# A change to a kernel

A Trainium2 kernel in raw Bass. Each change is traced through the code before it is run; then its result is given, and at the end why.

## The inputs

From the reference program:

~~~python
D_MODEL = 1024
BATCH = 1
SEQ = 512
DEPTH = 2
DEC_BATCH = 8
DEC_SEQ = 8
PAST_LEN = 1024
PAGE_SIZE = 128
N_A_LAYERS = DEPTH // 2
N_B_LAYERS = DEPTH - N_A_LAYERS
D_FF = 2816
CONV_WIDTH = 31
CONV_INNER = D_MODEL
GROUPS = ((128, 1), (512, 4), (2048, 16))
N_GROUPS = 3
HEADS_PER_GROUP = 8
HEAD_DIM = 64
ATTN_WIDTH = HEADS_PER_GROUP * HEAD_DIM
Q_WIDTH = N_GROUPS * ATTN_WIDTH
KV_WIDTH = N_GROUPS * 2 * ATTN_WIDTH
N_BUCKETS = 32
MAX_DISTANCE = 2048
QBLOCK = 128
EPS = 1e-6
NEG_INF = -1e30
kernel_name = "yoco_conformer_dilated_attn_step"
_drawn_inputs = setup_inputs
def setup_inputs(seed: int = 0) -> dict:
    key = jax.random.key(seed)
    ks = jax.random.split(key, 24)
    def nrm(k, shape, scale):
        return jax.random.normal(k, shape, jnp.float32) * scale
    def buf(w):
        return min(w, PAST_LEN)
    kvshape = (2, HEADS_PER_GROUP, HEAD_DIM)
    return {
        "x_prompt": nrm(ks[0], (BATCH, SEQ, D_MODEL), 1.0),
        "x_sample": nrm(ks[1], (DEC_BATCH, DEC_SEQ, D_MODEL), 1.0),
        "state_conv": nrm(ks[2], (N_A_LAYERS, DEC_BATCH, CONV_WIDTH - 1, CONV_INNER), 0.5),
        "cache_kv_w128": nrm(ks[3], (DEC_BATCH, buf(GROUPS[0][0])) + kvshape, 1.0),
        "cache_kv_w512": nrm(ks[4], (DEC_BATCH, buf(GROUPS[1][0])) + kvshape, 1.0),
        "cache_kv_w2048": nrm(ks[5], (DEC_BATCH, buf(GROUPS[2][0])) + kvshape, 1.0),
        "norms": 1.0 + nrm(ks[6], (DEPTH, 3, D_MODEL), 0.02),
        "ffn_w_in": nrm(ks[7], (DEPTH, 2, D_MODEL, 2 * D_FF), D_MODEL ** -0.5),
        "ffn_w_out": nrm(ks[8], (DEPTH, 2, D_FF, D_MODEL), D_FF ** -0.5),
        "conv_w_pw1": nrm(ks[9], (N_A_LAYERS, D_MODEL, 2 * CONV_INNER), D_MODEL ** -0.5),
        "conv_b_pw1": nrm(ks[10], (N_A_LAYERS, 2 * CONV_INNER), 0.02),
        "conv_w_dw": nrm(ks[11], (N_A_LAYERS, CONV_WIDTH, CONV_INNER), CONV_WIDTH ** -0.5),
        "conv_b_dw": nrm(ks[12], (N_A_LAYERS, CONV_INNER), 0.02),
        "conv_ln_g": 1.0 + nrm(ks[13], (N_A_LAYERS, CONV_INNER), 0.02),
        "conv_ln_b": nrm(ks[14], (N_A_LAYERS, CONV_INNER), 0.02),
        "conv_w_pw2": nrm(ks[15], (N_A_LAYERS, CONV_INNER, D_MODEL), CONV_INNER ** -0.5),
        "conv_b_pw2": nrm(ks[16], (N_A_LAYERS, D_MODEL), 0.02),
        "norm_kv": 1.0 + nrm(ks[17], (D_MODEL,), 0.02),
        "w_kv": nrm(ks[18], (D_MODEL, KV_WIDTH), D_MODEL ** -0.5),
        "attn_w_q": nrm(ks[19], (N_B_LAYERS, D_MODEL, Q_WIDTH), D_MODEL ** -0.5),
        "attn_w_o": nrm(ks[20], (N_B_LAYERS, ATTN_WIDTH, D_MODEL), ATTN_WIDTH ** -0.5),
        "rel_bias": nrm(ks[21], (N_BUCKETS, N_GROUPS * HEADS_PER_GROUP), 0.5),
        "norm_final": 1.0 + nrm(ks[22], (D_MODEL,), 0.02),
    }
def setup_inputs(seed=0):
    import zlib
    import numpy as np
    out = dict(_drawn_inputs(seed))
    spreads = {}
    factors = {'conv_ln_g': 4.029,
     'conv_ln_b': 4.637,
     'conv_b_pw2': 2.859,
     'norm_kv': 8.162,
     'norm_final': 8.045}
    for name, (base, spread) in spreads.items():
        noise = np.random.default_rng([zlib.crc32(name.encode()), seed]).standard_normal(out[name].shape)
        drawn = base * np.exp(spread * noise) if base else spread * noise
        out[name] = __import__('jax').numpy.asarray(drawn.astype(out[name].dtype))
    for name, factor in factors.items():
        out[name] = (out[name] * factor).astype(out[name].dtype)
    return out
~~~

## The kernel

This version passes the check below. Parts that the changes do not touch are left out, as marked.

~~~python
import concourse.bass as bass
from concourse import mybir
import numpy as np
f32, f32r = mybir.dt.float32, mybir.dt.float32r
ALU, ACT, AX = mybir.AluOpType, mybir.ActivationFunctionType, mybir.AxisListType
P = 128
D, FF, SEQ, NB, NT = 1024, 2816, 512, 8, 8
SMP = NB * NT
TOK = SEQ + SMP
HALF = TOK // 2
KD, KF = D // P, FF // P
CW = 31
# ... lines 13 to 15 left out
HEADS, HD, AW = 8, 64, 512
# ... lines 17 to 21 left out
TT = 5
# ... lines 23 to 26 left out
R_LEN = R0_LEN + 2 * R1_LEN
# ... lines 28 to 91 left out
def bias_onehots():
    one = np.zeros((33, R_LEN), np.float32)
    def put(col, ok, dist):
        one[np.where(ok, bucket(np.where(ok, dist, 0)), 32), col] = 1.0
# ... lines 96 to 119 left out
    rows = np.zeros((NT, P), np.float32)
# ... lines 121 to 125 left out
UNITS = 3 * NB
T_BANK, O_BANK = 5, 4
def prompt_unit(i):
    return divmod(i // 3 * 2 + i % 3, 4) if i % 3 < 2 else None
def sample_unit(i):
    return i // 3 if i % 3 == 2 else None
def sample_keys_of(s):
    e, x = divmod(s + 1, 3)
    return (e, x) if e < NB else None
def prompt_keys_of(s):
    j, g = divmod(s + 3, 6)
    return (j, g) if 0 < j < PAIRS and g < 3 else None
def turn_table():
    order = [(("kp", 0, g), "act") for g in range(3)]
    for s in range(-1, UNITS + 3):
# ... lines 141 to 147 left out
            order.append((("o", sample_unit(s - 3)), "dve"))
        if 0 <= s - 2 < UNITS:
            order += [(("p", s - 2, x), "act" if x == 1 else "dve") for x in range(3)]
    count, place = dict(act=0, dve=0), {}
    for q, (what, engine) in enumerate(order):
        count[engine] += 1
# ... lines 154 to 160 stand in the diff
    def mark(self, instruction):
        instruction.then_inc(self.sem, 1)
        self.n += 1
    def wait(self, back=0):
        at = self.n - back
        self.engine.wait_ge(self.sem, at if self.i is None else self.i * self.per + at)
    def loop(self, i, per):
        self.i, self.per, self.start = i, per, self.n
# ... lines 169 to 171 left out
def trunk_program(nc, I, O):
    sb0 = (nc.sbuf_usable_end - nc.sbuf_bytes_remaining + 63) // 64 * 64
    at = [sb0]
    def place(name, shape, dt=f32):
        t = nc.alloc_sbuf_tensor_at(name, shape, dt, offset=at[0])
        at[0] += (int(np.prod(shape[1:])) * 4 + 31) // 32 * 32
        return t
    xT = place("xT", [P, KD, 2, HALF])
    hH = place("hH", [P, KD, 2, HALF], f32r)
    hL = place("hL", [P, KD, 2, HALF], f32r)
# ... lines 182 to 184 left out
    rstd = place("rstd", [P, 2, HALF])
    par = place("par", [P, KD, NPAR])
    ident = place("ident", [P, P])
    ones = place("ones", [P, P])
    ta_at = at[0]
    ta = place("ta", [P, 2, HALF])
    tb = place("tb", [P, 2, HALF])
    eps = place("eps", [P, 1])
    rstdT = place("rstdT", [P, 8])
    keep = at[0]
    at[0] = rstd_at
    hSa = place("hSa", [P, 4, P], f32r)
    at[0] = ta_at
    junk = place("junk", [P, D])
    at[0] = ta_at
    hSb = place("hSb", [P, 4, P], f32r)
    at[0] = keep
# ... lines 202 to 205 left out
        at[0] = A0
# ... lines 207 to 210 left out
    at[0] = w_at
    wst = place("wst", [P, 4, 8 * P])
    at[0] = w_at + 10 * BLK * 4
    wHL = place("wHL", [P, 2, 2, 8 * P], f32r)
    wH, wL = wHL[:, :, 0, :], wHL[:, :, 1, :]
    at[0] = w_at + 4 * BLK * 4
    hlA = place("hlA", [P, 3, 2, BLK], f32r)
    at[0] = w_at + 4 * BLK * 4
    oWA = place("oWA", [P, 2 * NU * P], f32r)
    RAW = 10
    at[0] = w_at + RAW * BLK * 4
    raws = place("raws", [P, 3, 4 * BLK])
# ... lines 223 to 228 stand in the diff
    at[0] = A0 + 12 * BLK * 4
    tE = place("tE", [P, 3, KD // 2, 2, HALF], f32r)
    C0_ = at[0]
    actH, actL = place("actH", [P, NU, 2, HALF], f32r), place("actL", [P, NU, 2, HALF], f32r)
    assert at[0] <= A_END
    at[0] = C0_ + (2 * NU - 2) * TOK * 4
    diag = place("diag", [P, TT, P])
    assert at[0] <= A_END
    at[0] = sb0 + KD * TOK * 4
    tM = place("tM", [P, 4, KD // 2, 2, HALF], f32r)
    assert at[0] <= w_at
    def terms(skip, many, some):
        at[0] = C0_ + skip
        got = place(f"hM{many}{skip}", [P, many, 4, HALF]), place(f"hW{some}{skip}", [P, some, 4, HALF])
        assert at[0] <= A_END
        return got
    at[0] = C0_
    xr, parR = place("xr", [P, TT, D]), place("parR", [NPAR, D])
# ... lines 247 to 249 left out
    stR, ucat, cT, un, wR, wQ, id32 = region(
        ("stR", [120, 2, D]), ("ucat", [P, KD, UW]), ("cT", [P, KD, 2, HALF]),
        ("un", [P, KD, SMP]), ("wR", [P, NQ, KD, NS]), ("wQ", [P, 4, KD, NS]), ("id32", [P, 32]))
    c_at = A_END // 32 * 32 - 2 * KD * TOK * 4
    assert at[0] <= c_at
    at[0] = c_at
    cH, cL = place("cH", [P, KD, 2, HALF], f32r), place("cL", [P, KD, 2, HALF], f32r)
    at[0] = c_at
    uV, dW = place("uV", [P, 2, 4, VW]), place("dW", [P, 2, 4, NS, 32])
    assert at[0] <= c_at + 2 * KD * TOK * 4
    at[0] = A0
    cst = place("cst", [SMP, 2, D])
    at[0] = A0 + 2 * D * 4
    Rsb, sbias0 = place("Rsb", [24, R_LEN]), place("sbias0", [P, SC])
    at[0] = sb0 + KD * TOK * 4
# ... lines 265 to 277 left out
    at[0] = C0_
# ... lines 279 to 282 left out
    at[0] = A0 + (12 * 4 * P + 12 * SMP + 12 * 32 + 2 * 9 * AW) * 4
# ... lines 284 to 289 left out
    at[0] = H0
# ... lines 291 to 301 left out
    kn, vn = new_rows(ta), (new_rows(tb), new_rows(rstd))
    at[0] = H0
    yg, yst = place("yg", [P, KD, 2, HALF]), place("yst", [P, TT, D])
    assert at[0] <= w_at + 4 * BLK * 4
    ps = nc.alloc_psum_tensor("ps", [P, 8, 512], f32)
    def pair(p):
        return ps[:, 2 * p:2 * p + 2, 0:HALF]
    def tile(t, k):
        return t[:, k] if isinstance(k, int) else t[:, bass.ds(k, 1)].rearrange("p o a b -> p (o a) b")
    def tokens(t, k=None):
        return (t[:] if k is None else tile(t, k)).rearrange("p a b -> p (a b)")
# ... lines 313 to 320 left out
        return kk * P + (r if kk > 3 else 0)
    rvec = nc.dram_tensor("rvec", (24, R_LEN), f32, kind="Internal").ap()
    sbd = nc.dram_tensor("sbd", (P, SC), f32, kind="Internal").ap()
    kvs = nc.dram_tensor("kvs", (TOK, 6 * AW), f32, kind="Internal").ap()
    kvs3 = kvs.rearrange("t (g x) -> (t g) x", g=3)
    names = """par_in norms_in gain_t gain_ready xa_copied xs_t x_in0 x_in1 bias_in st_in rvec_out sbd_out sbias_in kv_out0 kv_out1 kv_copy cache_copy
# ... lines 327 to 333 stand in the diff
        b_in0 b_in1 t_mm t_act t_dve s_mm sm_ready p_ready dn_ready pn_ready pv_mm o_evac kc_in0 kc_in1 kc_in2
        vc_in0 vc_in1 yg_ready yt y_low y_high y_inv dve_self act_self pool_self""".split()
    S = {n: nc.alloc_semaphore(n) for n in names}
    w_in = [nc.alloc_semaphore(f"w_in{s}") for s in range(4)]
    HB, hn = {}, 0
    for name, k in (("pw1", 8), ("pw2", 8), ("kv", 8), ("q", 8), ("wo", 8)):
        HB[name] = hn
        hn += k
    XV = dict(ffn0_in=0, ffn0=1, pw1=2, ffn1_in=3, ffn1=4, kv=5, ffn2_in=5, ffn2=6, q=7, ffn3_in=8, ffn3=9, final=10)
    SQ = dict(pw1=1, ffn1_in=2, kv=3, ffn2_in=3, q=4, ffn3_in=5, final=6)
    GAIN = dict(ffn0_in=NORM, pw1=NORM + 1, ffn1_in=NORM + 2, kv=NORM_KV, ffn2_in=NORM + 3, q=NORM + 4,
                ffn3_in=NORM + 5, final=NORM_F)
    AFTER = ("pw1", "kv", "q", "final")
    ROUND = dict(ffn0_in=1, pw1=2, ffn1_in=3, ffn2_in=4, q=5, ffn3_in=6)
# ... lines 348 to 354 left out
    def parts(what, n, g, u, x):
        r = slot_row(n, g, u)
        if what[0] == "A":
            a, b = {"A1": (0, 1), "A2": (1, 3), "A3": (0, 3)}[what]
# ... lines 359 to 392 left out
    def _(sp):
        xp = I["x_prompt"][0].rearrange("(k p) n -> p k n", p=P)
        xs = I["x_sample"].rearrange("b t n -> (b t) n")
        def x_half(h):
            cols = slice(h * (D // 2), (h + 1) * (D // 2))
            sp.dma_start(xr[:, 0:4, cols], xp[:, :, cols]).then_inc(S[f"x_in{h}"], 16)
            sp.dma_start(xr[0:SMP, 4, cols], xs[:, cols]).then_inc(S[f"x_in{h}"], 16)
# ... lines 400 to 435 left out
        def after_units(n, ph):
            sp.wait_ge(S["f_ready"], split_no(n, 1, "SB", NU - 1))
# ... lines 438 to 548 left out
        for c in range(4, 12):
# ... lines 550 to 552 left out
            elif c < 8:
                if c == 7:
                    sp.wait_ge(S["std_ready"], ROUND["q"])
# ... lines 556 to 588 left out
        sp.wait_ge(S["sm_ready"], UNITS)
        stream("wo")
        sp.wait_ge(S["pv_mm"], UNITS)
# ... lines 592 to 596 left out
        for t in range(TT):
# ... lines 598 to 601 left out
            else:
                sp.dma_start(O["y_sample"].rearrange("b t n -> (b t) n"), yst[0:SMP, t, :]).then_inc(S["y_out"], 16)
        sp.wait_ge(S["y_out"], 16 * TT)
    @block.gpsimd
    def _(pool):
# ... lines 607 to 609 left out
        nc.gpsimd.affine_select(out=ident[:], in_=ident[:], compare_op=ALU.not_equal, fill=1.0, base=0,
                                pattern=[[-1, P]], channel_multiplier=1).then_inc(S["ident_ready"], 1)
        def squares(ph):
            n = SQ[ph] - 1
            for k in range(1, KD - (ph == "final")):
                pool.wait_ge(S["sq_in"], KD * n + k + 1)
                if k > 1:
                    pool.wait_ge(S["sq_added"], (KD - 2) * n + k - 1)
                nc.gpsimd.tensor_tensor(tokens(tb), tokens(tb), tokens(ta), ALU.add
                                        ).then_inc(S["sq_added" if k < KD - 1 else "sq_ready"], 1)
# ... lines 620 to 685 left out
        squares("ffn1_in")
        shift_cache(2, range(4, 8), "ffn1", 14, 35)
        squares("kv")
        for n in range(6):
# ... lines 690 to 693 left out
            pool.dma_start(kvs[SEQ:TOK, cols], kvst[0:SMP, n % 2, 4, :]).then_inc(out, 16)
        pool.wait_ge(S["kv_out0"], 16 * 6)
        pool.wait_ge(S["kv_out1"], 16 * 6)
        for g in range(3):
# ... lines 698 to 701 left out
            pool.dma_start(O[f"kv{g}_sample"][:, CACHE[g] - NT:].rearrange("b t v h d -> b t (v h d)"),
                           kvs[SEQ:TOK, cols].rearrange("(b t) n -> b t n", t=NT)).then_inc(S["kv_copy"], 16)
        shift_cache(1, ph="ffn2", start=7, every=17)
        squares("q")
        for i in range(UNITS):
            if prompt_unit(i):
                t, n = probabilities(i)
                pool.wait_ge(S["dn_ready"], i + 1)
# ... lines 710 to 716 stand in the diff
        me = Steps(act, S["act_self"])
        def split_high(c, s, size):
            if size is None:
                return
            if isinstance(c, int) and c < 2:
# ... lines 722 to 725 left out
            nc.scalar.copy(wH[:, s % 2, 0:size], wst[:, s, 0:size]).then_inc(S["w_h"], 1)
        def gain_high(ph, k):
            act.wait_ge(S["x_ready"], KD * XV[ph] + k + 1)
            g = column(k, GAIN[ph])
            if ph == "final":
                nc.scalar.mul(tokens(yg, k), tokens(xT, k), g).then_inc(S["yg_ready"], 1)
            else:
                nc.scalar.mul(tokens(hH, k), tokens(xT, k), g).then_inc(S["h_h"], 1)
        def square(ph, k):
            n = SQ[ph] - 1
            act.wait_ge(S["x_ready"], KD * XV[ph] + k + 1)
            if k > 1:
                act.wait_ge(S["sq_added"], (KD - 2) * n + k - 1)
            nc.scalar.activation(ta[:] if k else tb[:], xT[:, k], ACT.Square).then_inc(S["sq_in"], 1)
        def std(ph):
            act.wait_ge(S["ss_done"], SUMS[ph])
            nc.scalar.activation(rstd[:], pair(1), ACT.Sqrt, scale=1.0 / D, bias=eps[:, 0:1]
                                 ).then_inc(S["std_ready"], 1)
        def roots(n):
            if n == 0:
                me.wait()
                nc.scalar.activation(rstdT[:, 0:TT], rstdT[:, 0:TT], ACT.Sqrt, scale=1.0 / D, bias=eps[:, 0:1]
# ... lines 748 to 754 stand in the diff
                act.wait_ge(S["inv_done"], ROOT[n])
            act.wait_ge(S["t_ready"], term_no(n, KD // 2 - 1, 3))
            for t in range(4):
                nc.scalar.mul(diag[:, t], ident[:], rstdT[:, t:t + 1])
            nc.scalar.mul(diag[0:SMP, 4, 0:SMP], ident[0:SMP, 0:SMP], rstdT[0:SMP, 4:5]).then_inc(S["diag_ready"], 1)
        def scales_out(n, sample):
            act.wait_ge(S["bc_mm"], 2 * n + sample + 1)
            if sample:
                nc.scalar.copy(tokens(rstd)[:, SEQ:TOK], ps[:, 4, 0:SMP]).then_inc(S["std_ready"], 1)
            else:
                nc.scalar.copy(tokens(rstd)[:, 0:SEQ], ps[:, 4, :]).then_inc(S["bc_out"], 1)
        def std_tokens(ph):
            act.wait_ge(S["ssT_done"], ROUNDT[ph])
            nc.scalar.activation(rstdT[:, 0:TT], ps[:, 6, 0:TT], ACT.Sqrt, scale=1.0 / D, bias=eps[:, 0:1]
                                 ).then_inc(S["stdT_ready"], 1)
        def term_high(n, p, k):
            hM, hW = TERMS[n]
            m, w = p % hM.shape[1], p % hW.shape[1]
            ph = f"ffn{n}_in"
            act.wait_ge(S["x_ready"], KD * XV[ph] + 2 * p + k + 1)
            if k == 0 and p >= hW.shape[1]:
                act.wait_ge(S["t_ready"], term_no(n, p - hW.shape[1], 2))
            if k == 1 and p >= hM.shape[1]:
                act.wait_ge(S["t_ready"], term_no(n, p - hM.shape[1], 3))
            o = hW[:, w, 0:4:3] if k == 0 else hM[:, m, 0:3:2]
            nc.scalar.mul(o, xT[:, 2 * p + k], column(2 * p + k, GAIN[ph])).then_inc(S["t_x"], 1)
        def term_split_high(n, p, x):
            act.wait_ge(S["t_sum"], 3 * (KD // 2) * n + 3 * p + x)
            o, a = term_parts(n, p, x, 0)
            nc.scalar.copy(o, a).then_inc(S["t_h"], 1)
        def unit_high(n, g, what, u):
# ... lines 786 to 794 left out
            else:
                act.wait_ge(S["sums"], 3 * (unit_no(n, g, u) - 1) + (2 if what == "SA" else 3))
            o, a = parts(what, n, g, u, 0)
            nc.scalar.copy(o, a).then_inc(S["f_h"], 1)
        def out_high(n, g, m):
# ... lines 800 to 810 left out
            nc.scalar.copy(o, a).then_inc(S["f_h"], 1)
        def units_start(n, g, kinds=None):
            for what in kinds or KINDS[g]:
                unit_high(n, g, what, 0)
        def units(n, g):
            def silu(u):
                act.wait_ge(S["silu_in"], unit_no(n, g, u))
                nc.scalar.activation(ta[:], ta[:], ACT.Silu).then_inc(S["silu_done"], 1)
            def act_high(u):
                act.wait_ge(S["act_in"], unit_no(n, g, u))
                nc.scalar.copy(actH[:, u], tb[:]).then_inc(S["act_h"], 1)
            for u in range(NU):
# ... lines 823 to 832 left out
                nc.scalar.copy(cs[:, 0], ps[:, P_BANK["P1"], 0:HALF]).then_inc(S["p1_copied"], 1)
# ... lines 834 to 877 left out
        for row, name in ((B_DW, "conv_b_dw"), (LN_G, "conv_ln_g"), (LN_B, "conv_ln_b"), (B_PW2, "conv_b_pw2")):
# ... lines 879 to 893 left out
        def x_tile(k):
            act.wait_ge(S["x_t"], k + 1)
            nc.scalar.copy(tokens(xT, k)[:, 0:SEQ], ps[:, X_BANK[k], :]).then_inc(S["xa_copied"], 1)
# ... lines 897 to 918 left out
        def conv_out(n):
# ... lines 920 to 922 left out
            nc.scalar.activation(o[:, SEQ:TOK], ps[:, 1, 0:SMP], ACT.Identity, bias=b).then_inc(S["cp_ready"], 1)
        for ct in range(KD):
# ... lines 925 to 928 left out
            nc.scalar.activation(tb[:], tb[:], ACT.Sigmoid, bias=column(ct, B_PW1 + 1)).then_inc(S["glu_done"], 1)
            if ct > CD:
                conv_out(ct - 1 - CD)
        for n in range(4):
            rows = 30 if n < 2 else SMP
# ... lines 934 to 937 left out
        for k in range(KD):
# ... lines 939 to 941 left out
            nc.scalar.activation((ta, tb)[k % 2][:], cT[:, k], ACT.Square).then_inc(S["csq_ready"], 1)
# ... lines 943 to 949 left out
        for k in range(KD):
            act.wait_ge(S["ln_in"], k + 1)
            me.mark(nc.scalar.activation(cT[:, k], cT[:, k], ACT.Silu, scale=par[:, k:k + 1, LN_G],
                                         bias=par[:, k:k + 1, LN_B]))
            me.wait()
            nc.scalar.copy(cH[:, k], cT[:, k]).then_inc(S["h_h"], 1)
# ... lines 956 to 983 left out
        act.wait_ge(S["sq_ready"], SQ["kv"])
        for x in range(2):
            for src, c in ((hH, 0), (hL, SMP)):
                nx = nc.scalar.copy(hS[x][:, :, c:c + SMP], src[:, 4 * x:4 * x + 4, 1, HALF - SMP:HALF].bitcast(f32))
            nx.then_inc(S["hs_ready"], 1)
        for n in range(6):
            for s in range(4):
# ... lines 991 to 996 left out
                if s == 3:
# ... lines 998 to 1001 left out
                    nc.scalar.mul(kvst[0:SMP, n % 2, 4, :], ps[SMP:P, 4, :], rstdT[SMP:P, 4:5]).then_inc(S["kv_low"], 1)
# ... lines 1003 to 1021 left out
        def keys_sample(e, x, j):
# ... lines 1023 to 1025 left out
            nc.scalar.copy(kTs[:, j, a:a + n], turned(("ks", e, x, j))[:, 0:n]).then_inc(S["t_act"], 1)
# ... lines 1027 to 1039 left out
        for s in range(-1, UNITS + 3):
            if 0 <= s - 1 < UNITS:
# ... lines 1042 to 1049 left out
            if 0 <= s - 2 < UNITS:
                q, _, _ = TURN["p", s - 2, 1]
                act.wait_ge(S["t_mm"], q + 1)
                nc.scalar.copy(pT[:, 4:8, :].rearrange("p x n -> p (x n)"), turned(("p", s - 2, 1))
                               ).then_inc(S["t_act"], 1)
        act.wait_ge(S["pv_mm"], UNITS - 1)
        split_high(CB["wo"], 0, SIZE["wo"])
        act.wait_ge(S["o_evac"], UNITS - 1)
        for k in range(PAIRS):
            nc.scalar.copy(oH[:, k, 0], oT[:, k, 0]).then_inc(S["h_h"], 1)
        act.wait_ge(S["t_dve"], TURN["o", NB - 1][2])
        act.wait_ge(S["o_evac"], UNITS)
# ... lines 1062 to 1083 stand in the diff
            r = P if t < 4 else SMP
            if t == 0:
                act.wait_ge(S["y_inv"], 1)
            act.wait_ge(S["yt"], t + 1)
            nc.scalar.mul(yst[0:r, t, D // 2:D], ps[0:r, 2 * (t % 4) + 1, :], rstdT[0:r, t:t + 1]
                          ).then_inc(S["y_high"], 1)
    @block.vector
    def _(dve):
# ... lines 1092 to 1098 left out
        def gain_low(ph, k):
# ... lines 1100 to 1102 left out
            nc.vector.scalar_tensor_tensor(tile(hL, k), tile(xT, k), column(k, GAIN[ph]), tile(hH, k).bitcast(f32),
# ... lines 1104 to 1108 left out
        def invert_std(ph):
            dve.wait_ge(S["std_ready"], ROUND[ph])
            me.mark(nc.vector.reciprocal(rstd[:], rstd[:]))
            me.wait()
        def residual(ph, m, chunk, p, scale):
# ... lines 1114 to 1122 left out
            nx.then_inc(S["x_ready"], 1)
# ... lines 1124 to 1152 left out
        def sums_1_3(n, g, u):
            slot, count = LOAD[n, g, u]
            if u:
                dve.wait_ge(S["f_ready"], split_no(n, g, "SB", u - 1))
            elif g:
                dve.wait_ge(S["f_ready"], split_no(n, 0, "SB", NU - 1))
# ... lines 1159 to 1177 left out
        def units_start(n, g, kinds=None):
            for what in kinds or KINDS[g]:
                unit_low(n, g, what, 0)
        def units(n, g):
            B = P_BANK
            def sums_of_first(u):
# ... lines 1184 to 1186 left out
                nc.vector.tensor_tensor(cs[:, 1:3], ps[:, B["P6"]:B["P2"] + 1, 0:HALF],
                                        cs[:, 0:1].broadcast_to([P, 2, HALF]), ALU.add).then_inc(S["c11_out"], 1)
            def sums_of_second(u):
# ... lines 1190 to 1192 left out
                nc.vector.tensor_tensor(cs[:, 4:6], ps[:, B["P7"]:B["P5"] + 1, 0:HALF],
                                        cs[:, 1:2].broadcast_to([P, 2, HALF]), ALU.add).then_inc(S["u34_out"], 1)
            def up_sums(u):
                dve.wait_ge(S["f_mm"], product_no(n, g, "P4", u))
                dve.wait_ge(S["u34_out"], unit_no(n, g, u))
                nc.vector.tensor_tensor(tb[:, ::-1], ps[:, B["P5"]:B["P4"] + 1, 0:HALF],
                                        cs[:, 4:5].broadcast_to([P, 2, HALF]), ALU.add).then_inc(S["c22_out"], 1)
# ... lines 1200 to 1205 left out
            def gate_scale(u):
                dve.wait_ge(S["c12_out"], unit_no(n, g, u))
                if u == 0 and g == 0:
                    dve.wait_ge(S["std_ready"], ROUND[f"ffn{n}_in"])
                nc.vector.tensor_tensor(ta[:], cs[:, 2:4], rstd[:], ALU.mult).then_inc(S["silu_in"], 1)
            def gated(u):
                dve.wait_ge(S["c22_out"], unit_no(n, g, u))
                dve.wait_ge(S["silu_done"], unit_no(n, g, u))
                nc.vector.tensor_tensor(tb[:], ta[:], tb[:], ALU.mult).then_inc(S["act_in"], 1)
            def act_low(u):
                dve.wait_ge(S["act_h"], unit_no(n, g, u))
                nc.vector.tensor_tensor(actL[:, u], tb[:], actH[:, u].bitcast(f32), ALU.subtract
                                        ).then_inc(S["act_ready"], 1)
            for u in range(NU):
# ... lines 1220 to 1229 left out
                elif g == 0:
                    if n in ROOT:
                        dve.wait_ge(S["root_done"], ROOT[n])
                        nc.vector.reciprocal(rstdT[:, 0:TT], rstdT[:, 0:TT]).then_inc(S["inv_done"], 1)
# ... lines 1234 to 1269 left out
        def outputs(n, g):
            for m in range(KD):
# ... lines 1272 to 1277 left out
                if m >= 2:
                    dve.wait_ge(S["x_ready"], KD * XV[f"ffn{n}" if g == 0 else AFTER[n]] + m - 1)
# ... lines 1280 to 1285 left out
                nc.vector.tensor_tensor(xT[:, m], xT[:, m], px[m % 2], ALU.add).then_inc(S["x_ready"], 1)
# ... lines 1287 to 1297 left out
        nc.vector.memset(eps[:], EPS).then_inc(S["consts_ready"], 1)
# ... lines 1299 to 1301 left out
        def sample_part(g):
# ... lines 1303 to 1306 left out
            nc.vector.tensor_copy(o, ps[:, XS_BANK[g], 0:2 * SMP].rearrange("p (k n) -> p k n", k=2)
                                  ).then_inc(S["x_ready"], 2)
# ... lines 1309 to 1345 left out
        nc.vector.reduce_sum(id32[:], ident[:].rearrange("p (q i) -> p i q", q=NQ), AX.X).then_inc(S["wr_ready"], 1)
# ... lines 1347 to 1355 left out
        def taps(n):
            for x in range(done[0], min(done[0] + n, CD * CW)):
# ... lines 1358 to 1360 left out
                cs = c[:, SEQ:TOK].rearrange("p (b t) -> p b t", b=NB)
# ... lines 1362 to 1375 left out
        for ct in range(KD):
            size = NEXT_SIZE["pw1"] if ct == KD - 1 else SIZE["pw1"]
            for v in range(2):
# ... lines 1379 to 1383 left out
                nc.vector.tensor_tensor((ta, tb)[v][:], pair(2 + v), rstd[:], ALU.mult).then_inc(S["evac"], 1)
# ... lines 1385 to 1392 left out
            nc.vector.scalar_tensor_tensor(
                us[:, ct, :, 30:30 + NT], a[:, SEQ:TOK].rearrange("p (b t) -> p b t", b=NB), w,
                g[:, SEQ:TOK].rearrange("p (b t) -> p b t", b=NB), ALU.add, ALU.mult).then_inc(S["u_ready"], 1)
# ... lines 1396 to 1429 left out
        for n in range(6):
            for s in range(4):
                c = 4 * n + s + 2
                if n == 0 and s == 2:
                    dve.wait_ge(S["stdT_ready"], 1)
                    nc.vector.reciprocal(rstdT[:, 0:TT], rstdT[:, 0:TT]).then_inc(S["kv_evac"], 5)
# ... lines 1436 to 1438 left out
                if s == 3:
# ... lines 1440 to 1445 left out
                    dve.wait_ge(S["kv_low"], n + 1)
                    nc.vector.scalar_tensor_tensor(kvst[0:SMP, n % 2, 4, :], ps[0:SMP, 4, :], rstdT[0:SMP, 4:5],
                                                   kvst[0:SMP, n % 2, 4, :], ALU.mult, ALU.add).then_inc(S["kv_evac"], 1)
# ... lines 1449 to 1498 left out
        def values_out(i):
            dve.wait_ge(S["pv_mm"], i + 1)
            if prompt_unit(i):
                j, r = prompt_unit(i)
                o = tokens(oT, j)[:, 0:SEQ].rearrange("p (a r) -> p r a", r=4)
                nc.vector.tensor_copy(o[:, r, ::-1], ps[:, O_BANK, 0:P]).then_inc(S["o_evac"], 1)
            else:
                nc.vector.tensor_scalar(oSs[:], ps[:, O_BANK, 0:P], inv[:, i, 0:1], None, ALU.mult
                                        ).then_inc(S["o_evac"], 1)
# ... lines 1508 to 1534 left out
        for s in range(-1, UNITS + 3):
# ... lines 1536 to 1551 left out
            if 0 <= s - 1 < UNITS:
# ... lines 1553 to 1555 left out
            if 0 <= s - 2 < UNITS:
# ... lines 1557 to 1562 left out
        for m in range(KD + 2):
            if m < KD:
                residual("wo", m, CB["wo"] + m // 2, WO_PAIR[m], 1.0)
# ... lines 1566 to 1568 left out
            if 1 <= m <= KD:
                term_sums(3, *divmod(m - 1, 2))
            if m >= 2:
                p, k = divmod(m - 2, 2)
                for x in ((1,), (2, 3))[k]:
# ... lines 1574 to 1581 stand in the diff
        dve.wait_ge(S["sq_added"], (KD - 2) * n + KD - 2)
        nc.vector.tensor_tensor(tb[:], tb[:], ta[:], ALU.add).then_inc(S["sq_ready"], 1)
        dve.wait_ge(S["stdT_ready"], 2)
        nc.vector.reciprocal(rstdT[:, 0:TT], rstdT[:, 0:TT]).then_inc(S["y_inv"], 1)
        dve.wait_ge(S["y_inv"], 1)
        for t in range(TT):
            r = P if t < 4 else SMP
            dve.wait_ge(S["yt"], t + 1)
            nc.vector.tensor_scalar(yst[0:r, t, 0:D // 2], ps[0:r, 2 * (t % 4), :], rstdT[0:r, t:t + 1], None, ALU.mult
                                    ).then_inc(S["y_low"], 1)
    @block.tensor
    def _(pe):
# ... lines 1594 to 1599 left out
        def halves(p):
            return [ps[:, 2 * p + t, 0:HALF] for t in range(2)]
        def square_sum(bank=2):
            for t in range(2):
                nx = nc.tensor.matmul(ps[:, bank + t, 0:HALF], ones[:], tb[:, t, :], start=True, stop=True)
            return nx
        def square_sum_tokens(bank=6):
            t_ = tokens(tb)
# ... lines 1608 to 1611 left out
        def in_phase(ph):
            n, cb, mb = CHUNKS[ph] // 4, CB[ph], MB[ph]
            def body(i, first):
                if first:
                    pe.wait_ge(S["px_ready"], out_no(2, 1, KD - 2))
                for s in range(4):
                    pe.wait_ge(S["w_ready"], i * 4 + (cb + s + 1))
                    pe.wait_ge(S["evac"], i * 4 + (mb + s + 1))
                    if first and s == 3:
                        pe.wait_ge(S["std_ready"], ROUND[ph])
# ... lines 1622 to 1627 left out
                    if first and s == 0:
                        pe.wait_ge(S["sq_ready"], SQ[ph])
                        square_sum().then_inc(S["ss_done"], 1)
# ... lines 1631 to 1633 left out
        WEIGHTS = {**{x: (hlA[:, q, 0], hlA[:, q, 1]) for q, x in enumerate(("P1", "P4", "P2"))},
                   **{x: (hlS[:, q, 0], hlS[:, q, 1]) for q, x in enumerate(("P6", "P7", "P5", "P3"))}}
        TERM = {"P1": tE[:, 0], "P5": tE[:, 1], "P6": tE[:, 2], "P2": tM[:, 0], "P7": tM[:, 1], "P3": tM[:, 2],
                "P4": tM[:, 3]}
        def quarter(what, p):
            out = ps[:, P_BANK[what], 0:HALF]
# ... lines 1640 to 1646 left out
        def product(what):
            for p in range(KD // 2):
                quarter(what, p)
        def parameters():
            pe.wait_ge(S["par_in"], 16 * 8)
            for k in range(KD):
# ... lines 1653 to 1658 stand in the diff
                if p == 0:
                    pe.wait_ge(S["f_ready"], split_no(n, 0, {"P1": "A1", "P2": "A2", "P4": "A2", "P6": "SA", "P7": "SA",
                                                             "P5": "SB", "P3": "SB"}[what], 0))
                pe.wait_ge(S["t_ready"], term_no(n, p, {"P1": 1, "P5": 1, "P6": 2}.get(what, 3)))
                quarter(what, p)
            if n == 2:
# ... lines 1665 to 1673 left out
            else:
                if n == 0:
                    pe.wait_ge(S["x_ready"], KD)
                    pe.wait_ge(S["gain_ready"], 1)
                for p in range(3):
                    for what in ("P1", "P6", "P2"):
                        part(what, p)
                    if p == 0:
# ... lines 1682 to 1688 stand in the diff
                    parameters()
                pe.wait_ge(S["x_ready"], x + KD)
# ... lines 1691 to 1696 stand in the diff
            if n == 0:
                pe.wait_ge(S["par_ready"], 1)
            nc.tensor.matmul(ps[:, 4, :], ones[:], diag[:, 0:4].rearrange("p a b -> p (a b)"), start=True, stop=True
                             ).then_inc(S["bc_mm"], 1)
        def units(n, g):
# ... lines 1702 to 1705 left out
            else:
                ready("A1", 0)
                pe.wait_ge(S["px_ready"], out_no(n, 0, KD - 2))
                product("P1")
                ready("A2", 0)
# ... lines 1711 to 1713 left out
                ready("SB", 0)
# ... lines 1715 to 1718 left out
            def cycle(i, u):
# ... lines 1720 to 1722 left out
                pe.wait_ge(S["f_ready"], at(split_no(n, g, "A1" if u == 1 else "A3", u), 3))
                pe.wait_ge(S["p1_copied"], at(before, 1))
                product("P1")
                if u == 1:
                    if g == 0:
                        pe.wait_ge(S["bc_out"], n + 1)
                        nc.tensor.matmul(ps[:, 4, 0:SMP], ones[0:SMP, :], diag[0:SMP, 4, 0:SMP], start=True, stop=True
                                         ).then_inc(S["bc_mm"], 1)
# ... lines 1731 to 1735 left out
                pe.wait_ge(S["f_ready"], at(split_no(n, g, "SA", u), 3))
                product("P6")
                product("P7")
                pe.wait_ge(S["f_ready"], at(split_no(n, g, "SB", u), 3))
# ... lines 1740 to 1747 left out
        def outputs(n, g):
            pe.wait_ge(S["u34_out"], unit_no(n, g, NU - 1))
            def body(i, first):
                for m in range(2):
                    pe.wait_ge(S["f_ready"], i * 2 + split_no(n, g, "out", m))
                    if not first:
                        pe.wait_ge(S["x_ready"], i * 2 + (KD * XV[f"ffn{n}" if g == 0 else AFTER[n]] + m - 1))
                    for k in range(NU):
                        if first and m == 0 and k in (0, NU - 1):
                            pe.wait_ge(S["act_ready"], unit_no(n, g, NU - 2 if k == 0 else NU - 1))
# ... lines 1758 to 1768 left out
        pe.wait_ge(S["ident_ready"], 1)
# ... lines 1770 to 1775 left out
        for k in range(KD):
# ... lines 1777 to 1780 left out
            elif k == 7:
                pe.wait_ge(S["x_ready"], 4)
# ... lines 1783 to 1807 left out
        def convolve(n):
# ... lines 1809 to 1820 left out
            for k in range(NS):
                for g in range(4):
                    x = uV[:, s, g, 30 + SEQ:30 + SEQ + NB * (30 + NT) - 2]
                    x = bass.AP(x.tensor, x.offset + 4 * k, [list(x.ap[0]), [30 + NT, NB], [1, NT]])
                    nx = nc.tensor.matmul(ps[32 * g:32 * g + 32, 1, 0:SMP].rearrange("p (b t) -> p b t", b=NB),
                                          dW[:, s, g, k, :], x, start=k == 0, stop=k == NS - 1,
                                          tile_position=(0, 32 * g))
# ... lines 1828 to 1839 left out
        for c in range(16):
# ... lines 1841 to 1850 left out
            if c == 0:
                pe.wait_ge(S["sq_ready"], SQ["pw1"])
                square_sum().then_inc(S["ss_done"], 1)
            if c in (1, 2):
                state_tiles(c - 1)
            if c % 2 and (c - 3) // 2 >= CD:
                convolve((c - 3) // 2 - CD)
                if (c - 3) // 2 > CD:
                    if (c - 3) // 2 == CD + 1:
                        pe.wait_ge(S["std_ready"], ROUND["pw1"])
# ... lines 1861 to 1920 left out
        for m in range(2, KD):
            pe.wait_ge(S["w_ready"], CB["pw2"] + m + 1)
            pe.wait_ge(S["x_ready"], KD * XV["ffn1_in"] + m - 1)
# ... lines 1924 to 1928 left out
        def kv_columns(n, first):
            for s in range(4):
# ... lines 1931 to 1933 left out
                for t in range(TT):
                    if s == 0 and not first:
                        pe.wait_ge(S["kv_evac"], n * 5 + (t + 1))
                    if t == 4 and first and s % 2 == 0:
                        pe.wait_ge(S["hs_ready"], s // 2 + 1)
# ... lines 1939 to 1951 left out
                if first and s == 1:
                    pe.wait_ge(S["sq_ready"], SQ["kv"])
                    square_sum_tokens().then_inc(S["ssT_done"], 1)
# ... lines 1955 to 2032 left out
        def values(i):
            pe.wait_ge(S["t_act"], TURN["p", i, 1][2])
            pe.wait_ge(S["t_dve"], TURN["p", i, 2][2])
            if i:
                pe.wait_ge(S["o_evac"], i)
            if prompt_unit(i):
# ... lines 2039 to 2041 left out
                for kk in range(6):
                    for h in range(2):
                        q = slice(HD * h, HD * (h + 1))
                        nx = nc.tensor.matmul(ps[q, O_BANK, 0:P], vin[j % 2][:, kk if kk < 4 else 4 * (kk - 3) + r, q],
                                              pT[:, 6 * h + kk, :], start=kk == 0, stop=kk == 5,
                                              tile_position=(0, HD * h))
# ... lines 2048 to 2058 left out
        def sample_out(i):
            out = bank_for(("o", sample_unit(i)))
            pe.wait_ge(S["o_evac"], i + 1)
            nc.tensor.transpose(out[:, 0:P], oSs[:], ident[:]).then_inc(S["t_mm"], 1)
# ... lines 2063 to 2065 left out
        for s in range(-1, UNITS + 3):
# ... lines 2067 to 2081 left out
            if 0 <= s - 2 < UNITS:
                for x in range(3):
                    turn(s - 2, x)
        def wo_half(m, t):
            for k in range(PAIRS):
                if m == 0:
                    pe.wait_ge(S["h_ready"], HB["wo"] + PAIRS * t + k + 1)
                cols = slice(k * 2 * P + m % 2 * P, k * 2 * P + m % 2 * P + P)
                out, wh, wl = ps[:, 2 * WO_PAIR[m] + t, 0:HALF], wH[:, m // 2 % 2, cols], wL[:, m // 2 % 2, cols]
                nc.tensor.matmul(out, wh, oH[:, k, t, :], start=k == 0, stop=False)
                nc.tensor.matmul(out, wh, oL[:, k, t, :], start=False, stop=False)
# ... lines 2093 to 2109 stand in the diff
            r = P if t < 4 else SMP
            return nc.tensor.transpose(ps[0:r, 2 * (t % 4) + k // 4, k % 4 * P:(k % 4 + 1) * P],
                                       ygf[:, k, t * P:t * P + r], ident[:])
        pe.wait_ge(S["yg_ready"], KD - 1)
        for t in range(2):
            for k in range(KD - 1):
                turn_out(t, k)
        pe.wait_ge(S["sq_ready"], SQ["final"])
        square_sum_tokens().then_inc(S["ssT_done"], 1)
# ... lines 2119 to 2121 left out
        for t in range(2, TT):
            if t == 3:
                pe.wait_ge(S["stdT_ready"], 2)
            elif t == 4:
# ... lines 2126 to 2131 left out
_OUTS = (("y_prompt", (1, SEQ, D)), ("y_sample", (NB, NT, D)), ("conv_prompt", (1, 1, CW - 1, D)),
         ("conv_sample", (1, NB, CW - 1, D)), ("kv0_prompt", (1, 128, 2, HEADS, HD)),
# ... lines 2134 to 2148 left out
~~~

## The check

Each version is built for the chip and then run in the instruction-level simulator with its race detector on. The run must end, and the outputs must be finite and agree with the reference within bounds. A version can fail by a data race, a semaphore race, a deadlock, NaN or inf, wrong values, a read of memory that it has not written, or a refusal by the build. The simulator fills memory that was never written with NaN and refuses most reads of bytes that still belong to an earlier tile.

## Change 1, to the kernel above

~~~diff
--- before.py
+++ after.py
@@ -154,7 +154,7 @@
         place[what] = (q, engine, count[engine])
     return [what for what, _ in order], place
 TURNS, TURN = turn_table()
-WO_PAIR = (2, 0, 3, 1, 2, 3, 0, 1)
+WO_PAIR = (0, 1, 3, 0, 1, 3, 0, 1)
 class Steps:
     def __init__(self, engine, sem):
         self.engine, self.sem, self.n, self.i, self.per = engine, sem, 0, None, 0
@@ -223,6 +223,7 @@
     hlS, cs = region(("hlS", [P, 4, 2, BLK], f32r), ("cs", [P, 6, HALF]))
     assert at[0] <= A0 + 12 * BLK * 4
     px = (cs[:, 0:2], cs[:, 2:4])
+    sum_rows = cs[0:64, 4:6].rearrange("p a b -> p (a b)")[:, 0:TOK - 2 * P]
     at[0] = A0
     oWB = place("oWB", [P, 2 * NU * P], f32r)
     oW = (oWA, oWB)
@@ -327,7 +328,7 @@
         state_copy conv_out y_out w_h w_ready pe_chunk wo_even evac x_ready h_h h_ready
         f_in0 f_in1 f_in2 sums f_h f_ready f_mm fo_mm t_x t_sum t_h t_ready p1_copied c11_out u34_out c22_out
         c12_out silu_in px_ready
-        sq_in sq_added sq_ready ss_done std_ready ssT_done stdT_ready silu_done act_in act_h act_ready kv_low hs_ready root_done inv_done diag_ready bc_mm bc_out ident_ready
+        sq_in sq_added sq_ready ss_done std_ready ssT_done stdT_ready silu_done act_in act_h act_ready kv_low hs_ready row_out root_done inv_done diag_ready bc_mm bc_out ident_ready
         consts_ready par_t par_ready x_t b_mm b_ev sel_ready glu_done st_t st_ready u_ready u_t u_ev
         c_ready mu_mm cc_ready csq_ready var_mm lnstd_ready ln_in kv_evac wr_ready wq_in taps_ready uv_in0 uv_in1 uv_gp0 uv_gp1
         conv_mm cp_ready un_ready q_ready k_in v_in0 v_in1
@@ -710,7 +711,6 @@
                 for h in range(2):
                     nx = nc.gpsimd.tensor_scalar(t[:, h, 0:n], t[:, h, 0:n], inv[:, i, h:h + 1], 1.0, ALU.mult, ALU.mult)
                 nx.then_inc(S["pn_ready"], 1)
-        squares("ffn3_in")
         squares("final")
     @block.scalar
     def _(act):
@@ -748,7 +748,8 @@
                                      ).then_inc(S["root_done"], 1)
                 return
             act.wait_ge(S["ss_done"], SUMS[f"ffn{n}"])
-            nc.scalar.activation(rstdT[:, 0:TT], ps[:, 4, 0:TT], ACT.Sqrt, scale=1.0 / D, bias=eps[:, 0:1]
+            a = HALF + SMP // 2 if n == 3 else 0
+            nc.scalar.activation(rstdT[:, 0:TT], ps[:, 4, a:a + TT], ACT.Sqrt, scale=1.0 / D, bias=eps[:, 0:1]
                                  ).then_inc(S["root_done"], 1)
         def scales(n):
             if n in ROOT:
@@ -1062,22 +1063,30 @@
         for k in range(PAIRS):
             nc.scalar.copy(oH[:, k, 1], oT[:, k, 1]).then_inc(S["h_h"], 1)
         split_high(CB["wo"] + 1, 1, SIZE["wo"])
+        units_start(3, 0, ("SA", "SB"))
+        def square_for_pe(k):
+            n = SQ["ffn3_in"] - 1
+            if k > 1:
+                act.wait_ge(S["sq_added"], (KD - 2) * n + k - 1)
+            nc.scalar.activation((tb, ta)[k % 2][:], xT[:, k], ACT.Square).then_inc(S["sq_in"], 1)
         for m in range(KD + 1):
             if m < KD:
                 if m % 2:
                     c = m // 2 + 2
                     split_high(CB["wo"] + c, c % 4, SIZE["wo"] if c < 4 else NEXT_SIZE["wo"])
                 term_high(3, *divmod(m, 2))
-                square("ffn3_in", m)
+                square_for_pe(m)
             if m:
                 p, k = divmod(m - 1, 2)
                 for x in ((1,), (2, 3))[k]:
                     term_split_high(3, p, x)
-            if m == 0:
-                units_start(3, 0, ("SA", "SB"))
-            elif m == 6:
+            if m == 4:
                 act.wait_ge(S["w_ready"], CB["wo"] + CHUNKS["wo"])
-                units_start(3, 0, ("A1", "A2"))
+                units_start(3, 0, ("A1",))
+            elif m == 5:
+                units_start(3, 0, ("A2",))
+        act.wait_ge(S["sq_ready"], SQ["ffn3_in"])
+        nc.scalar.copy(sum_rows, ps[0:64, 4, 0:TOK - 2 * P]).then_inc(S["row_out"], 1)
         feed_forward(3)
         std_tokens("final")
         for t in range(TT):
@@ -1574,8 +1583,10 @@
                     term_split_low(3, p, x)
             if m == 0:
                 units_start(3, 0, ("SA", "SB"))
-            elif m == 7:
-                units_start(3, 0, ("A1", "A2"))
+            elif m == 5:
+                units_start(3, 0, ("A1",))
+            elif m == 6:
+                units_start(3, 0, ("A2",))
         feed_forward(3)
         n = SQ["final"] - 1
         dve.wait_ge(S["sq_in"], KD * n + KD)
@@ -1653,6 +1664,29 @@
                 nx = nc.tensor.transpose(ps[:, 4, k * NPAR:(k + 1) * NPAR], parR[:, k * P:(k + 1) * P],
                                          ident[0:NPAR, 0:NPAR])
             nx.then_inc(S["par_t"], 1)
+        def add_square(k):
+            n, t = SQ["ffn3_in"] - 1, tokens((tb, ta)[k % 2])
+            pe.wait_ge(S["sq_in"], KD * n + k + 1)
+            for g, (a, b) in enumerate(((0, 2 * P), (2 * P, TOK))):
+                nx = nc.tensor.matmul(ps[32 * g:32 * g + 32, 4, 0:b - a], ones[:, 0:32], t[:, a:b], start=k == 0,
+                                      stop=k == KD - 1, tile_position=(0, 32 * g))
+            if k < KD - 2:
+                nx.then_inc(S["sq_added"], 1)
+            elif k == KD - 1:
+                nx.then_inc(S["sq_ready"], 1)
+        def turn_sums():
+            a = HALF + SMP // 2
+            pe.wait_ge(S["row_out"], 1)
+            for t in range(2):
+                nc.tensor.matmul(ps[:, 4, a + t:a + t + 1], sum_rows[0:32, t * P:(t + 1) * P], ident[0:32, 0:1],
+                                 start=True, stop=True, tile_position=(0, 0))
+            for t in range(2):
+                nc.tensor.matmul(ps[:, 4, a + 2 + t:a + 3 + t], sum_rows[32:64, t * P:(t + 1) * P], ident[32:64, 32:33],
+                                 start=True, stop=True, tile_position=(32, 0))
+            for q in range(2):
+                nx = nc.tensor.matmul(ps[SMP * q:SMP * q + SMP, 4, a + 4:a + 5], sum_rows[32:64, 2 * P:2 * P + SMP],
+                                      ident[32:64, 32:33], start=True, stop=True, tile_position=(32, SMP * q))
+            nx.then_inc(S["ss_done"], 1)
         def first_unit(n):
             x = KD * XV[f"ffn{n}_in"]
             def part(what, p):
@@ -1682,7 +1716,10 @@
                         pe.wait_ge(S["x_ready"], x + KD - 1)
                     for what in ("P7", "P5"):
                         part(what, p)
-                if n:
+                if n == 3:
+                    add_square(KD - 2)
+                    add_square(KD - 1)
+                elif n:
                     pe.wait_ge(S["sq_ready"], SQ[f"ffn{n}_in"])
                     square_sum_tokens(4).then_inc(S["ss_done"], 1)
                 else:
@@ -1691,6 +1728,8 @@
                 for p in range(3):
                     for what in ("P4", "P3"):
                         part(what, p)
+                if n == 3:
+                    turn_sums()
                 for what in FIRST[0]:
                     part(what, 3)
             pe.wait_ge(S["diag_ready"], n + 1)
@@ -2093,17 +2132,18 @@
                 nx = nc.tensor.matmul(out, wl, oH[:, k, t, :], start=False, stop=k == PAIRS - 1)
             return nx
         pe.wait_ge(S["w_ready"], CB["wo"] + 1)
-        pe.wait_ge(S["o_evac"], UNITS)
         wo_half(0, 0)
         wo_half(1, 0)
         for m in range(KD):
             if m % 2 == 0:
                 pe.wait_ge(S["w_ready"], CB["wo"] + m // 2 + 1)
-            if m >= 4:
-                pe.wait_ge(S["x_ready"], KD * XV["ffn3_in"] + WO_PAIR.index(WO_PAIR[m]) + 1)
+            if m >= 3:
+                pe.wait_ge(S["x_ready"], KD * XV["ffn3_in"] + m - 2)
             if m >= 2:
                 wo_half(m, 0)
             wo_half(m, 1).then_inc(S["wo_even" if m % 2 == 0 else "pe_chunk"], 1)
+            if m >= 2:
+                add_square(m - 2)
         feed_forward(3)
         ygf = yg[:].rearrange("p k a b -> p k (a b)")
         def turn_out(t, k):
~~~

### Trace

1. The hunks, in order.
- `WO_PAIR` becomes (0,1,3,0,1,3,0,1): wo outputs use PSUM banks 0-1, 2-3 and 6-7, leaving 4-5.
- `sum_rows`: fp32 view of `cs[0:64, 4:6]`, 320 of 576 columns.
- New semaphore `row_out`.
- Pool loses `squares("ffn3_in")` with its `sq_added` and `sq_ready` increments.
- `roots(3)` reads `ps[:, 4, 320:325]`.
- ACT: `units_start` calls move, `square_for_pe` alternates `tb`/`ta`, a copy goes from bank 4 to `sum_rows`.
- DVE: A1 at m=5, A2 at m=6.
- PE: new `add_square` and `turn_sums`, both writing bank 4, called in `first_unit(3)`.
- PE wo loop: `o_evac >= UNITS` wait removed, `x_ready` wait changed, `add_square(m - 2)` added.

2. `sq` counts. With `SQ["ffn3_in"] = 5`, n = 4. Pool gave 6 `sq_added` (k=1..6) and one `sq_ready`. `add_square` gives `sq_added` for k=0..5 (values 25..30) and `sq_ready` at k=7 (value 5). The totals match, so `squares("final")` with n=5 keeps its base of 30. `square_for_pe(2)` waits 24+2-1 = 25, the matmul that read `tb` for k=0; k=7 waits 30, the read of `ta` for k=5. `add_square(k)` waits `sq_in >= 33+k`. Each buffer reuse is covered.

3. `square_for_pe` has no `x_ready` wait. It follows `term_high(3, p, k)`, which waits `KD*XV + 2p + k + 1` = 64+m+1 on the same queue. The read of `xT[:, m]` is ordered.

4. WO pair reuse. Before the loop, halves (0,0) and (1,0) write banks 0 and 2. m=0 writes bank 1, m=1 bank 3, m=2 banks 6 and 7. m=3 reuses pair 0 and waits 64+1, the residual of m=0. m=5 reuses pair 3 and waits 64+3, the residual of m=2. m=7 reuses pair 1 and waits 64+5, the residual of m=4. All match a period of three.

5. Do the early writes to banks 0 and 2 collide with attention readers, now that `o_evac >= UNITS` is gone? `wo_half(0, 0)` waits `h_ready`, which derives from ACT after `o_evac >= UNITS - 1`. `stream("wo")` is issued after `sm_ready >= UNITS`, and PE waits `w_ready`, so the score readers are finished. The removed wait guarded `O_BANK = 4` when pair 2 came first. Bank 4 is now first written by `add_square(0)`, behind `sq_in`, which ACT raises after `o_evac >= UNITS`. The banks chosen by `bank_for` are left out; `wo_half(0, 1)` waits on `h_ready`, which derives from `h_h` increments behind `t_dve` and `o_evac`, so banks 1, 3, 6 and 7 come later than those. Nothing printed opens a race here.

6. Accumulation in bank 4. g=0 writes partitions 0-31, columns 0:256; g=1 writes partitions 32-63, columns 0:320. The Trainium skill, PSUM — Partial Sum Buffer, states that a first matmul clears the written-bits only in the quadrants it writes, so the two groups are independent. Could a product clear them between k=5 and k=6? `P_BANK` is left out. The passing code keeps `square_sum_tokens(4)` live in bank 4 across P4, P3 and the p=3 parts until `diag_ready`, so no product can live in bank 4. The groups stay intact.

7. Copy to `sum_rows`. It reads `ps[0:64, 4, 0:320]`. Partitions 0-31, columns 256:320 are not written by `add_square`. They hold earlier contents: the matmul `ps[:, 4, :]` wrote all 512 columns for n=0..2. The values are finite and `turn_sums` reads only columns 0:256 of partitions 0-31. Is `cs[:, 4:6]` free? Its next writer `sums_of_second(0)` follows the products at p=3, which PE issues after `turn_sums`. Earlier uses of that region in attention end before the wo phase. The copy is behind `sq_ready >= 5`, and `turn_sums` is behind `row_out`.

8. Values of `turn_sums`. a = 288+32 = 320. `sum_rows[0:32, t*P:(t+1)*P].T @ ident[0:32, 0:1]` picks row 0: tokens 0-255 into columns 320 and 321. `ident[32:64, 32:33]` picks partition 32: tokens 256-511 into columns 322 and 323, and tokens 512-575 into column 324, on partitions 0-63 and 64-127. All 128×5 elements read by `roots(3)` are written, and later `start=True` clears bits only. The operands are fp32 in SBUF, and tile rows 0 and 32 match their start partitions. The arithmetic is right.

9. Neighbours on PE inside `turn_sums`. The second matmul has `tile_position=(0, 0)`, 32 rows, output `ps[:, 4, 321:322]` on all four quadrants. The third has `tile_position=(32, 0)`, 32 rows, output `ps[:, 4, 322:323]`, the same bank and the same quadrants. Both are 32×128 tiles of one tiling mode at different rows. No increment is attached to the first two matmuls and no `wait_ge` stands between the loops. Does queue order suffice? The Trainium skill, TensorE: Matmul & The Clock Gate, states that matmuls on distinct row groups run concurrently, starting a few nanoseconds apart. The PSUM page states that different row tiles may not access one bank at the same time, that software must synchronise them, and that such writes into one bank and quadrant raise the collision error or give silently wrong sums at one or two columns. Disjoint columns do not help, since the unit is bank × quadrant. The printed tiled matmuls of the passing code (`convolve`, `values`) and `add_square` differ only in column tile. This pair is an unguarded bank conflict on every schedule.

10. Moved `units_start`. ACT now runs SA and SB before the loop, waiting on DVE `sums`; the order on both engines stays SA, SB, A1, A2, so the `f_h` and `f_ready` numbering holds. The bodies of `unit_high` and `unit_low` are left out. `hlA` (w_at+4·BLK to +10·BLK) overlaps `wst`. At m=4 ACT waits `w_ready >= CB+4`, which needs the split of chunk 3, issued by ACT at m=3. DVE lines 1566-1568 that raise it are left out. The split at m=5 covers chunk 4 with `NEXT_SIZE["wo"]`, whose value is not printed. No cycle follows from the printed lines.

11. Deadlock through PE. `add_square(m - 2)` needs ACT trip m-2, which needs residual m-2, which needs `wo_half(m - 2, 1)`, already issued. ACT trip m waits `add_square(m - 2)`, issued in PE trip m. ACT trip 7 waits `add_square(5)` in PE trip 7. `add_square(6)` and `add_square(7)` follow parts p=0..2, whose terms ACT splits by trip 6 and whose A2 comes at trip 5. ACT then waits `sq_ready`, copies, and `roots(3)` waits `ss_done` from `turn_sums`. The chain runs forward.

12. Weighing. Counts, pair reuse and values hold. The overlap questions of steps 5 and 10 rest on lines left out and are only possible. The certain finding is step 9: row tiles 0 and 32 write bank 4 back to back with nothing between them. The build may refuse the pattern, or the detector may accept same-engine order, but the forecast is a PSUM bank conflict reported as a data race in `turn_sums`.

Verdict before the run: it fails with a data race (chance of passing: 33 in 100).

### Result

The version failed with a data race.

~~~text
PsumBankConflict: PSUM bank conflict (core 0): PE WRITE(ps) and the earlier PE WRITE(ps) both use PSUM bank 4, partitions 0-31, and nothing orders them: the earlier instruction is PE instruction #13331 and engine PE is only synchronized with PE instructions through #13311. PSUM collision: two Tensor Engine matmuls from different row tiles (stationary operands at SBUF partitions 0 and 32, tiling mode 32x128) write the same PSUM bank quadrant (partitions 0-127 and 0-127) without ordering. The PE array runs different row tiles of one tiling mode concurrently; on trn2 this is NRT error 1004 (PSUM_COLLISION) at 4 or more fp32 columns per matmul and silently wrong sums at 1-2 columns.
Prior Instruction I-18236 :  PE Matmult out=[dt.float32@ps_set+2369:[[4096, 128], [1, 1]]] in=[dt.float32@ident_55_set:[[128, 32], [1, 1]], dt.float32@cs_71_set+1280:[[1728, 32], [1, 128]]] start_tensor_calc=True stop_tensor_calc=True tile_size=(32, 128) tile_position=(0, 0) 
Current Instruction I-18237 :  PE Matmult out=[dt.float32@ps_set+2370:[[4096, 128], [1, 1]]] in=[dt.float32@ident_55_set+4128:[[128, 32], [1, 1]], dt.float32@cs_71_set+56448:[[1728, 32], [1, 128]]] start_tensor_calc=True stop_tensor_calc=True tile_size=(32, 128) tile_position=(32, 0) 
~~~

## Trying a fix

Step 9 found this fault. I-18236 and I-18237 are the second and third matmuls of `turn_sums`, at columns 321 and 322 of bank 4. A completion wait is needed only where row tile 0 gives way to row tile 32; everything after it stays on row tile 32.

~~~diff
--- before.py
+++ after.py
@@ -329,5 +329,5 @@
         f_in0 f_in1 f_in2 sums f_h f_ready f_mm fo_mm t_x t_sum t_h t_ready p1_copied c11_out u34_out c22_out
         c12_out silu_in px_ready
-        sq_in sq_added sq_ready ss_done std_ready ssT_done stdT_ready silu_done act_in act_h act_ready kv_low hs_ready row_out root_done inv_done diag_ready bc_mm bc_out ident_ready
+        sq_in sq_added sq_ready ss_done std_ready ssT_done stdT_ready silu_done act_in act_h act_ready kv_low hs_ready row_out row_turned root_done inv_done diag_ready bc_mm bc_out ident_ready
         consts_ready par_t par_ready x_t b_mm b_ev sel_ready glu_done st_t st_ready u_ready u_t u_ev
         c_ready mu_mm cc_ready csq_ready var_mm lnstd_ready ln_in kv_evac wr_ready wq_in taps_ready uv_in0 uv_in1 uv_gp0 uv_gp1
@@ -1679,6 +1679,8 @@
             pe.wait_ge(S["row_out"], 1)
             for t in range(2):
-                nc.tensor.matmul(ps[:, 4, a + t:a + t + 1], sum_rows[0:32, t * P:(t + 1) * P], ident[0:32, 0:1],
-                                 start=True, stop=True, tile_position=(0, 0))
+                nx = nc.tensor.matmul(ps[:, 4, a + t:a + t + 1], sum_rows[0:32, t * P:(t + 1) * P], ident[0:32, 0:1],
+                                      start=True, stop=True, tile_position=(0, 0))
+            nx.then_inc(S["row_turned"], 1)
+            pe.wait_ge(S["row_turned"], 1)
             for t in range(2):
                 nc.tensor.matmul(ps[:, 4, a + 2 + t:a + 3 + t], sum_rows[32:64, t * P:(t + 1) * P], ident[32:64, 32:33],
~~~

The increment sits on the second row-tile-0 matmul, and PE waits for it before the first row-tile-32 matmul, so bank 4 is free by then. `turn_sums` runs once, so a count of 1 is exact and cannot deadlock. The other four outputs share row tile 32. The risk is a fault hidden later in `feed_forward(3)`: the reuse of `cs`, the 32x64 tiles, or values. The wo phase has already run without a report. Chance of passing: 84 in 100.

The patched version passed the check.

The run confirms that the patched version ends without a race and that its values agree; it was not run on a chip. The patch cures the fault: the wait lets the last write of row tile 0 complete before the first of row tile 32. It gives up only the overlap of these two row tiles in `turn_sums`. The printed lines show no other place to mend.

## Why change 1 failed

The rule that decides the case is in the Trainium skill, PSUM — Partial Sum Buffer: different row tiles of one tiling mode may not write one bank × quadrant unordered, even at different columns. A chip would be harmed too: by that page, writes of one or two columns give silently wrong sums, and `roots(3)` turns these sums into scales. Before the change the printed tiled matmuls differed only in the column tile.

The trace in hindsight. Step 9 decided it and named the pair that the run then reported.

Step 7 goes beyond the printed code at "They hold earlier contents: the matmul `ps[:, 4, :]`": attention wrote bank 4 again later, since `O_BANK = 4` and `values` writes `ps[q, O_BANK, 0:P]`. Its printed writes cover columns 0:128 only, and the lines that would show the last writer of columns 256:320 are left out, so which contents they hold was a guess. The result does not rest on them: the patched version still copies those columns, and `turn_sums` reads only columns 0:256 on partitions 0-31.

Steps 5, 6, 7 and 10 rested on left-out lines (`bank_for`, `P_BANK`, `unit_high`, `NEXT_SIZE`). The patched version keeps all of the change's lines there and passes, so these doubts close in the simulator only. The doubt of step 12 is settled: the build accepted the pattern and the detector did not accept queue order.

To carry over. Where a change adds small-K matmuls whose `tile_position` differs in the row, check whether any two from different row tiles of one tiling mode, consecutive or not, write the same PSUM bank × quadrant with nothing but queue order between them; if so the later must wait for the earlier's completion, or they must share one row tile or use different banks or quadrants. Disjoint columns and PE queue order do not protect them.
